# A change to a kernel

A Trainium2 kernel in raw Bass. Each change is traced through the code before it is run; then its result is given, and at the end why.

## The inputs

From the reference program:

~~~python
D_MODEL = 1024
BATCH = 1
SEQ = 128
DEPTH = 4
DEC_BATCH = 1
DEC_SEQ = 256
PAST_LEN = 128
GRID_W = 64
N_MIXERS = 3
N_ATTN_LAYERS = (DEPTH + 2) // 3
N_CONV_LAYERS = (DEPTH + 1) // 3
N_HGRN_LAYERS = DEPTH // 3
N_MOD = 9
N_NORMS = 6
D_FF = 2816
FFN_RES = 0.5
ATTN_HEADS = 16
ATTN_KV_HEADS = 4
ATTN_GROUPS = ATTN_HEADS // ATTN_KV_HEADS
HEAD_DIM = 64
ATTN_DIM = ATTN_HEADS * HEAD_DIM
WINDOW = 128
BLOCK = 128
ATTN_SCALE = HEAD_DIM ** -0.5
ROPE_BASE = 10000.0
ROPE_PAIRS_PER_AXIS = HEAD_DIM // 4
CONV_WIDTH = 3
HGRN_HEADS = 8
HGRN_DK = 128
HGRN_DV = D_MODEL // HGRN_HEADS
HGRN_FD = HGRN_HEADS * HGRN_DK
CHUNK = 16
EPS = 1e-6
kernel_name = 'hybrid_diffusion_prefix_trunk_step'
_drawn_inputs = setup_inputs
def setup_inputs(seed: int = 0) -> dict:
    key = jax.random.key(seed)
    ks = jax.random.split(key, 24)
    nrm = lambda k, shape, s: jax.random.normal(k, shape, jnp.float32) * s
    D = D_MODEL
    qkv_dim = ATTN_DIM + 2 * ATTN_KV_HEADS * HEAD_DIM
    return {
        'x_prompt': nrm(ks[0], (BATCH, SEQ, D), 1.0),
        'x_sample': nrm(ks[1], (DEC_BATCH, DEC_SEQ, D), 1.0),
        'cache_k': nrm(ks[2], (DEC_BATCH, N_ATTN_LAYERS, PAST_LEN, ATTN_KV_HEADS, HEAD_DIM), 1.0),
        'cache_v': nrm(ks[3], (DEC_BATCH, N_ATTN_LAYERS, PAST_LEN, ATTN_KV_HEADS, HEAD_DIM), 1.0),
        'state_hgrn': nrm(ks[4], (DEC_BATCH, N_HGRN_LAYERS, 2, HGRN_HEADS, HGRN_DK, HGRN_DV), 0.5),
        'c': nrm(ks[5], (DEC_BATCH, D), 1.0),
        'c_ctx': nrm(ks[6], (D,), 1.0),
        'w_ada': nrm(ks[7], (DEPTH, D, N_MOD * D), 0.5 * D ** -0.5),
        'b_ada': nrm(ks[8], (DEPTH, N_MOD * D), 0.01),
        'norm_g': 1.0 + nrm(ks[9], (DEPTH, N_NORMS, D), 0.05),
        'w_ffn_in': nrm(ks[10], (DEPTH, 2, D, 2 * D_FF), D ** -0.5),
        'w_ffn_out': nrm(ks[11], (DEPTH, 2, D_FF, D), D_FF ** -0.5),
        'w_attn_qkv': nrm(ks[12], (N_ATTN_LAYERS, D, qkv_dim), D ** -0.5),
        'w_attn_o': nrm(ks[13], (N_ATTN_LAYERS, ATTN_DIM, D), ATTN_DIM ** -0.5),
        'attn_sink': nrm(ks[14], (N_ATTN_LAYERS, ATTN_HEADS), 1.0),
        'w_conv_in': nrm(ks[15], (N_CONV_LAYERS, D, 3 * D), D ** -0.5),
        'conv_w': nrm(ks[16], (N_CONV_LAYERS, CONV_WIDTH, D), CONV_WIDTH ** -0.5),
        'conv_b': nrm(ks[17], (N_CONV_LAYERS, D), 0.01),
        'w_conv_out': nrm(ks[18], (N_CONV_LAYERS, D, D), D ** -0.5),
        'w_hgrn_in': nrm(ks[19], (N_HGRN_LAYERS, D, 3 * HGRN_FD + 2 * D), D ** -0.5),
        'hgrn_lb': nrm(ks[20], (2, DEPTH, HGRN_FD), 1.0),
        'hgrn_norm_g': 1.0 + nrm(ks[21], (N_HGRN_LAYERS, HGRN_DV), 0.05),
        'w_hgrn_out': nrm(ks[22], (N_HGRN_LAYERS, D, D), D ** -0.5),
    }
def setup_inputs(seed=0):
    import zlib
    import numpy as np
    out = dict(_drawn_inputs(seed))
    spreads = {}
    factors = {'state_hgrn': 8.0, 'attn_sink': 8.0, 'conv_b': 22.205, 'hgrn_norm_g': 17.066}
    for name, (base, spread) in spreads.items():
        noise = np.random.default_rng([zlib.crc32(name.encode()), seed]).standard_normal(out[name].shape)
        drawn = base * np.exp(spread * noise) if base else spread * noise
        out[name] = jnp.asarray(drawn.astype(out[name].dtype))
    for name, factor in factors.items():
        out[name] = (out[name] * factor).astype(out[name].dtype)
    return out
~~~

## The kernel

This version passes the check below. Parts that the changes do not touch are left out, as marked.

~~~python
from contextlib import ExitStack
import numpy as np
import concourse.bass as bass
from concourse import mybir
F32 = mybir.dt.float32
F32R = mybir.dt.float32r
I32 = mybir.dt.int32
ALU = mybir.AluOpType
ACT = mybir.ActivationFunctionType
AX_X = mybir.AxisListType.X
P = 128
D = 1024
# ... lines 13 to 15 left out
NT = T // P
DEPTH = 4
D_FF = 2816
FC = D_FF // P
# ... lines 20 to 33 left out
def host_constants():
# ... lines 35 to 58 left out
    attn = np.concatenate([rot, dup.reshape(P, -1), duprot.reshape(P, -1), cos, sin * sign,
# ... lines 60 to 68 left out
    return {"k_base": base, "k_attn": np.ascontiguousarray(attn), "k_masks": masks.reshape(P, -1)}
# ... lines 70 to 74 left out
def build(nc, ins, outs, n_sub=12):
    W = ins
    sub_kind = ["ffn", "attn", "ffn", "ffn", "conv", "ffn", "ffn", "hgrn", "ffn", "ffn", "attn", "ffn"][:n_sub]
    N_SUB = len(sub_kind)
# ... lines 79 to 82 left out
    def at_a(f):
        return 0 if f == 0 else 3 * f - 1 if f <= FC - 3 else 56 + 2 * (f - FC + 3)
    def at_b(f):
        return at_a(f) + 1
    def at_o(f):
        return 3 * f + 4 if f < FC - TAIL else 3 * FC - TAIL + f - (FC - TAIL)
    def ffn_blocks(s):
        layer, f = s // 3, (s % 3) // 2
        w_in, w_out = W["w_ffn_in"][layer, f], W["w_ffn_out"][layer, f]
        mine = [None] * (3 * FC)
        for c in range(FC):
            mine[at_a(c)] = col_block(w_in, c * P)
            mine[at_b(c)] = col_block(w_in, D_FF + c * P)
            mine[at_o(c)] = row_block(w_out, c)
        return [], mine
    def mixer_blocks(s):
        if sub_kind[s] == "attn":
            w_in, w_out = W["w_attn_qkv"][s // 9], W["w_attn_o"][s // 9]
            mine = [Phase(s, "qkv", 3, lambda i, j: col_block(w_in, (4 * i + j) * P))]
        elif sub_kind[s] == "conv":
            w_in, w_out = W["w_conv_in"][0], W["w_conv_out"][0]
            mine = [Phase(s, "conv_z", 4, lambda i, j: col_block(w_in, (2 * i + j // 2) * P + D + (j % 2) * D)),
                    Phase(s, "conv_g", 2, lambda i, j: col_block(w_in, (4 * i + j) * P))]
        else:
            w_in, w_out = W["w_hgrn_in"][0], W["w_hgrn_out"][0]
            mine = [Phase(s, name, 2, lambda i, j, n=n: col_block(w_in, (4 * i + j) * P + n * D))
                    for n, name in enumerate(("hgrn_q", "hgrn_v", "hgrn_ff", "hgrn_fb", "hgrn_g"))]
        return mine, [ph.src(i, j) for ph in mine for i in range(ph.groups) for j in range(4)] + [
            row_block(w_out, c) for c in range(DC)]
    phases, blocks, first_block, in_blocks, use_end, uses = [], [], [], [], [], [0] * 4
    for s in range(N_SUB):
        mine, srcs = ffn_blocks(s) if sub_kind[s] == "ffn" else mixer_blocks(s)
        first_block.append(len(blocks))
        at = len(blocks)
        for ph in mine:
            ph.block0, ph.use0 = at, list(uses)
            at += 4 * ph.groups
            uses = [u + ph.groups for u in uses]
        in_blocks.append(at - len(blocks))
        use_end.append(list(uses))
        phases.append(mine)
        blocks += srcs
    first_block.append(len(blocks))
    def n_blocks(s):
# ... lines 127 to 144 stand in the diff
        return [(u, 2 * (f % FOLD_F) + n) for n in range(2)] if u < u1 else []
    direct_units, used_before, slab_number, slab_freed, fold_number = {}, {}, {}, {}, {}
    used, directs, folds, taken = 4, 2, 0, []
    for s in range(N_SUB):
        for u in range(*units_of[s]):
            direct_units[u], used_before[u] = directs, used
            for k in range(DC):
                slab_number[u, k] = len(taken)
                if sub_kind[s] == "ffn":
                    folds += 2
                    fold_number[u, k] = folds
                    taken.append(("fold", folds))
                else:
                    taken.append(("half", used + 1 + k // (DC // 2)))
            directs += sub_kind[s] != "ffn"
            used += 1 if sub_kind[s] == "ffn" else 2
    fold_number_units = {u for u, k in fold_number}
    def turns_of(s):
        return {p + MIX_TURN: h // 2 for p, h in gaps_of(s).items() if h % 2 == 1}
    def ada_src(u, k):
        return W["w_ada"][u // N_MOD, k * P:(k + 1) * P, (u % N_MOD) * D:(u % N_MOD + 1) * D]
    def mod_cols(u):
        return slice(u * DC, (u + 1) * DC)
    def norm_col(s, post):
        return (s // 3 * N_NORMS + (s % 3) * 2 + post) * DC
    at = [16544]
    end_of_sbuf = 229344
    def place(name, shape, dt, offset=None):
        size = int(np.prod(shape[1:])) * 4
        size = (size + 31) // 32 * 32
        if offset is None:
            offset = at[0]
            at[0] += size
            assert at[0] <= end_of_sbuf, (name, at[0])
        return nc.alloc_sbuf_tensor_at(name, shape, dt, offset=offset)
    def pool_of(*spans):
        spans = [list(x) for x in spans]
        def put(name, shape, dt=F32):
            size = (int(np.prod(shape[1:])) * 4 + 31) // 32 * 32
            for sp in spans:
                if sp[0] + size <= sp[1]:
                    sp[0] += size
                    return place(name, shape, dt, sp[0] - size)
# ... lines 188 to 244 left out
    a_read, b_read, h2_hi_made, h2_lo_made = sem("a_read"), sem("b_read"), sem("h2_hi_made"), sem("h2_lo_made")
# ... lines 246 to 249 left out
    ada_turned, mods_made = sem("ada_turned"), sem("mods_made")
    s_ready, g_ready, cols_step = sem("s_ready"), sem("g_ready"), sem("cols_step")
# ... lines 252 to 256 left out
    hf_low, hf_high = sem("hf_low"), sem("hf_high")
    h_low_made, h_high_made, h_lo_made = sem("h_low_made"), sem("h_high_made"), sem("h_lo_made")
# ... lines 259 to 264 left out
    def stores_until(s):
        return 2 * sub_kind[:s].count("attn")
    def need(eng, signal, n):
        if n > 0:
            eng.wait_ge(signal, n)
# ... lines 270 to 371 left out
    def sp_core_start(sp, s):
        if sub_kind[s] == "attn":
# ... lines 374 to 381 left out
        elif sub_kind[s] == "hgrn":
            sp_hgrn_start(sp, s)
    def sp_core(sp, s):
        if sub_kind[s] == "attn":
# ... lines 386 to 389 left out
        elif sub_kind[s] == "hgrn":
            sp_hgrn_core(sp, s)
    def pe_core(pe, s):
# ... lines 393 to 395 left out
        if sub_kind[s] == "hgrn":
            pe_hgrn_core(pe, s)
        if sub_kind[s] != "attn":
# ... lines 399 to 474 left out
    def act_mix(act, ph, i, half):
# ... lines 476 to 486 left out
        elif ph.kind.startswith("hgrn"):
            act_hgrn_mix(act, ph, i, half)
    def act_core(act, s):
        A = nc.scalar.activation
        if sub_kind[s] == "hgrn":
            act_hgrn_core(act, s)
        if sub_kind[s] != "attn":
# ... lines 494 to 525 left out
    def dve_mix(dve, ph, i, half):
# ... lines 527 to 555 left out
        elif ph.kind.startswith("hgrn"):
            dve_hgrn_mix(dve, ph, i, half)
    def dve_core(dve, s):
        V = nc.vector
        if sub_kind[s] == "hgrn":
            dve_hgrn_core(dve, s)
        if sub_kind[s] != "attn":
# ... lines 563 to 615 left out
    def gp_mix(gp, ph, i):
        G = nc.gpsimd
        if ph.kind == "conv_g":
            for j in range(4):
                c = 4 * i + j
                gp.wait_ge(mix_hi_made, DC * mixer_number(ph.s) + c + 1)
                G.tensor_tensor(o_lo[:, c, :], tmp[:, j, :], o_hi[:, c, :].bitcast(F32),
                                ALU.subtract).then_inc(o_lo_made, 1)
    def gp_core(gp, s):
        G = nc.gpsimd
        if sub_kind[s] == "hgrn":
            gp_hgrn_core(gp, s)
        if sub_kind[s] != "attn":
            return
        a = attn_number(s)
        gp.wait_ge(attn_in, 16 * 5 * (a + 1))
        G.tensor_scalar(sink8[:, :], sink[:, :], 1.0 / SCALE, None, ALU.mult).then_inc(sink8_made, 1)
        for r in range(ROPE):
            gp.wait_ge(rope_rot, ROPE * a + r + 1)
            if r < KVH:
                gp.wait_ge(k_dup_copied, KVH * a + r + 1)
# ... lines 637 to 647 left out
    def sp_hgrn_core(sp, s):
        sp.wait_ge(sig_made, 4 * HG)
        sp.wait_ge(mods_made, units_end[s])
# ... lines 651 to 664 left out
    def pe_hgrn_core(pe, s):
        mm = nc.tensor.matmul
        pe.wait_ge(mods_made, units_end[s])
# ... lines 668 to 774 left out
    def act_hgrn_core(act, s):
# ... lines 776 to 780 left out
        act.wait_ge(mods_made, units_end[s])
# ... lines 782 to 926 left out
    def gp_hgrn_core(gp, s):
        G = nc.gpsimd
        mi = mixer_number(s)
        gp.wait_ge(mods_made, units_end[s])
        def body(i):
            for z in range(2):
                gp.wait_ge(k_init[z], 2 * i + 2)
                G.tensor_tensor(hg_ks[z][:, :], hg_kr[z][:, 0, :], hg_kr[z][:, 1, :], ALU.add).then_inc(k_step[z], 1)
            for lv in range(LEVELS):
                for z in range(2):
                    if lv == 0:
                        gp.wait_ge(q_step[z], Q_STEPS * i + 1)
                    gp.wait_ge(scr_done[z], SCORE_STEPS * i + 2 + lv)
                    gp.wait_ge(k_step[z], K_STEPS * i + 1 + 2 * lv)
# ... lines 941 to 946 left out
                    else:
                        gp.wait_ge(t_step[z], T_STEPS * i + 1 + lv)
# ... lines 949 to 954 left out
            for z in range(2):
                gp.wait_ge(var_read[z], i + 1)
                G.tensor_tensor(hg_r[z][:, 4:4 + NT], hg_r[z][:, 0:NT], m_half, ALU.pow).then_inc(root_made[z], 1)
            for z in range(2):
                gp.wait_ge(mix_hi_made, DC * mi + 2 * i + z + 1)
# ... lines 960 to 977 left out
    def _(sp):
        def load_block(b):
            need(sp, w_lo_made, b - RAW + 1)
# ... lines 981 to 997 left out
        def read_gains(s):
            sp.wait_ge(g_written, 16 * (s + 1))
            need(sp, og_made, 2 * NT * s)
            src = g_dram[s:s + 1].rearrange("s g c p -> s (g c p)").to_broadcast([P, 2 * D])
            sp.dma_start(g_rows[:, :, :].rearrange("p g d -> p (g d)"), src).then_inc(g_landed, 16)
        def sub_layer(s):
            b0 = first_block[s]
            slabs = {}
            if sub_kind[s] == "ffn":
                for f in range(FC):
# ... lines 1008 to 1013 left out
            for b in range(n_blocks(s)):
# ... lines 1015 to 1018 left out
                if sub_kind[s] == "ffn":
# ... lines 1020 to 1023 left out
            if sub_kind[s] != "ffn":
# ... lines 1025 to 1056 left out
    def _(pe):
# ... lines 1058 to 1068 left out
        def first_blocks(s, banks):
            b0, n = first_block[s], 2 * NT * (s + 1)
            for pair in range(DC // 2):
                pe.wait_ge(h_low_made if pair < 2 else h_high_made, n - 1 + pair % 2)
                for j, bank in enumerate(banks):
                    if pair == 0:
                        pe.wait_ge(w_lo_made, b0 + j + 1)
                    for k in (2 * pair, 2 * pair + 1):
                        for w in (w_hi, w_lo):
                            mm(psum[bank][:, 0:T], w[:, (b0 + j) % RING, k * P:(k + 1) * P], h_hi[:, k, :],
                               start=(k == 0 and w is w_hi), stop=False)
# ... lines 1080 to 1091 left out
            for n in range(2):
                last = mm(psum[2 * t + n][:, :], lo[:, tokens(t)], w_hi[:, b % RING, columns(n)], start=False,
                          stop=closes)
            return last
        def moving_out(s, c):
            if sub_kind[s] == "ffn":
                return h2_hi[:, c % H2, :], h2_lo[:, c % H2, :]
            return o_hi[:, c, :], o_lo[:, c, :]
        def out_ready(s, c):
            if sub_kind[s] == "ffn":
                pe.wait_ge(h2_lo_made, FC * ffn_number(s) + c + 1)
            else:
                pe.wait_ge(o_lo_made, DC * mixer_number(s) + c + 1 + CREDIT)
        def out_block(s, c, b, between=None):
            pe.wait_ge(w_lo_made, b + 1)
            out_ready(s, c)
            hi, lo = moving_out(s, c)
            for t in range(NT):
                last = out_tile(b, t, hi, lo, c == 0, False)
                if t == 1 and between is not None:
                    between()
            last.then_inc(block_done, 1)
        def turn_normed(e, t):
            for half in range(2):
                pe.wait_ge(hn_made, 2 * (NT * e + t) + half + 1)
                for k in range(4 * half, 4 * half + 4):
                    last = nc.tensor.transpose(psum[2 * t + half][:, k % 4 * P:(k % 4 + 1) * P],
                                               hn[:, t % 2, k * P:(k + 1) * P], ident)
                last.then_inc(hn_turned, 1)
        def out_tail(s, chunks, b):
            e = s + 1
            for t in range(NT):
                for n, c in enumerate(chunks):
                    if t == 0:
                        pe.wait_ge(w_lo_made, b + n + 1)
                        out_ready(s, c)
                    hi, lo = moving_out(s, c)
                    last = out_tile(b + n, t, hi, lo, False, n == TAIL - 1)
                    if t == NT - 1:
                        last.then_inc(block_done, 1)
                        if n == 0 and e < N_SUB:
                            turn_normed(e, 0)
                if t < NT - 1:
# ... lines 1135 to 1141 stand in the diff
                for q in range(4):
                    last = mm(psum[bank][32 * q:32 * q + 32, 0:ADA_COLS], cond[:, k, :],
                              slab(n)[:, q * ADA_COLS:(q + 1) * ADA_COLS], start=(n == 0), stop=(n == DC // 2 - 1),
                              tile_position=(0, 32 * q))
            last.then_inc(ada_used, 1)
        def fold_up(u, bank):
            pe.wait_ge(fold_made, fold_number[u, DC - 1])
            for g in range(2):
                for q in range(4):
                    last = mm(psum[bank][32 * q:32 * q + 32, 0:ADA_COLS], pick[:, g, :],
                              fold[:, g, q * ADA_COLS:(q + 1) * ADA_COLS], start=(g == 0), stop=(g == 1),
                              tile_position=(0, 32 * q))
            last.then_inc(ada_used, 1)
        def ada_turn(u, bank):
            if u in fold_number_units:
                pe.wait_ge(rows_copied, u + 1)
            else:
                pe.wait_ge(rows_made, direct_units.get(u, u) + 1)
            for c in range(2):
                out = psum[bank][:, 0:16].rearrange("p (q c g) -> p c q g", c=2, g=2)[:, c]
                last = mm(out, ada_rows[:, c * P:(c + 1) * P], sel, start=True, stop=True)
            last.then_inc(ada_turned, 1)
        def slab_landed(half):
            def slab(n):
                number = slab_number[half // 2, half % 2 * (DC // 2) + n]
                pe.wait_ge(ada_landed[number % (DC // 2)], 16 * (number // (DC // 2) + 1))
                return ada_raw[:, number % (DC // 2), :]
            return slab
        def ffn(s):
            b0, n0 = first_block[s], FC * ffn_number(s)
            folds = folds_of(s)
            for f in range(FC):
                if f == 0:
                    first_blocks(s, (6, 7))
                else:
                    pe.wait_ge(a_read, n0 + f)
                    in_block(b0 + at_a(f), 6)
                    pe.wait_ge(b_read, n0 + f)
                    in_block(b0 + at_b(f), 7)
                unit = folds.get(f)
                turn = None
                if unit is not None:
                    pe.wait_ge(a_read, n0 + f + 1)
                    fold_up(unit, 6)
                    turn = lambda u=unit: ada_turn(u, 6)
                if 1 <= f <= FC - TAIL:
                    out_block(s, f - 1, b0 + at_o(f - 1), turn)
                if unit is not None:
                    pe.wait_ge(mods_made, unit + 1)
            out_tail(s, range(FC - TAIL, FC), b0 + at_o(FC - TAIL))
        def mixer(s):
            b0, n_in = first_block[s], in_blocks[s]
            gaps, turns = gaps_of(s), turns_of(s)
            for p in range(n_in):
                if p == 1:
                    first_blocks(s, (0, 1))
                elif p > 1:
                    ph = [x for x in phases[s] if x.block0 <= b0 + p][-1]
                    pe.wait_ge(bank_free[p % 4], ph.use0[p % 4] + (b0 + p - ph.block0) // 4 + 1)
# ... lines 1201 to 1214 stand in the diff
                    pe.wait_ge(bank_free[x], use_end[s][x] + 1)
                pe.wait_ge(mods_made, units_end[s])
            elif sub_kind[s] == "hgrn":
                for z in range(2):
                    pe.wait_ge(st_copied[z], PAIRS + 1)
            for c in range(DC - TAIL):
                out_block(s, c, b0 + n_in + c)
            out_tail(s, range(DC - TAIL, DC), b0 + n_in + DC - TAIL)
        def turn(n, source, rows):
            bank = n % 4
            if n >= 4:
                pe.wait_ge(turn_copied_v if n % 2 == 0 else turn_copied_a, (n - 4) // 2 + 1)
            nc.tensor.transpose(psum[bank][:, 0:rows], source, base_k[0:rows, 0:rows]).then_inc(turn_done, 1)
        pe.wait_ge(consts_in, 16)
        pe.wait_ge(vec_in, 16 * 11)
        for n, rows in enumerate(VEC_ROWS):
            turn(n, vin[0:rows, n, :], rows)
        pe.wait_ge(turn_copied_v, 3)
        pe.wait_ge(turn_copied_a, 3)
        for t in range(NT):
            turn_normed(0, t)
        pe.wait_ge(cond_made, 3)
        for half in range(4):
            if half % 2 == 1:
                pe.wait_ge(rows_copied, half // 2 + 1)
            elif half > 0:
                pe.wait_ge(rows_made, half // 2)
            def slab(n, half=half):
                pe.wait_ge(ada_first_in[4 * half + n], 16)
                return ada_first[4 * half + n]
            ada_half(half, 6, slab)
            if half % 2 == 1:
                need(pe, mods_made, half // 2)
                ada_turn(half // 2, 7)
        pe.wait_ge(mods_made, 2)
        pe.wait_ge(picks_set, 3)
        for s in range(N_SUB):
            if sub_kind[s] == "ffn":
                ffn(s)
            else:
                mixer(s)
    @blk.scalar
    def _(act):
        A = nc.scalar.activation
        def split(b):
            if b >= len(blocks):
                return
            act.wait_ge(raw_landed[b % RAW], 16 * (b // RAW + 1))
            need(act, block_done, b - RING + 1)
            A(w_hi[:, b % RING, :], raw[:, b % RAW, :], ACT.Copy).then_inc(w_hi_made, 1)
        def ada_copy(half, bank):
            u = half // 2
            act.wait_ge(ada_used, used_before.get(u, 2 * u) + 1)
            need(act, ada_turned, u)
            A(ada_rows[:, :], psum[bank][:, 0:ADA_COLS], ACT.Copy).then_inc(rows_copied, 1)
        def ffn(s):
            b0, n0 = first_block[s], FC * ffn_number(s)
            folds = folds_of(s)
            split_to = 6
            for f in range(FC):
                for b in range(split_to, at_a(f) + 6):
                    split(b0 + b)
                split_to = max(split_to, at_a(f) + 6)
                act.wait_ge(block_done, b0 + at_a(f) + 1)
                need(act, b_read, n0 + f - 1)
                A(tmp[:, f % 2, :], psum[6][:, 0:T], ACT.Silu).then_inc(a_read, 1)
                split(b0 + split_to)
                split_to += 1
                if f in folds:
                    ada_copy(2 * folds[f], 6)
            for b in range(split_to, n_blocks(s) + 2):
                split(b0 + b)
        def mixer(s):
            b0, n_in = first_block[s], in_blocks[s]
            gaps = gaps_of(s)
            for ph in phases[s]:
                if ph.kind == "hgrn_q":
                    act_lower_bound(act)
                for i in range(ph.groups):
                    for half in range(2):
                        act_mix(act, ph, i, half)
                        p = ph.block0 - b0 + 4 * i + 2 * half
                        split(b0 + p + 6)
# ... lines 1298 to 1304 stand in the diff
        def out_squares(e, t):
            s = e - 1
            if t < NT - 1:
                act.wait_ge(acc_done, (NT - 1) * s + t + 1)
            else:
                act.wait_ge(block_done, first_block[e])
            for n in range(2):
                if n == 1:
                    act.wait_ge(og_made, 2 * (NT * s + t) + 1)
                number = square_number(e, t, n, False)
                act.wait_ge(squares_made, number - 2)
                A(junk[number % 3], psum[2 * t + n][:, :], ACT.Square, scale=1.0 / 32,
                  accum_out=o_ss[:, 2 * t + n:2 * t + n + 1]).then_inc(squares_made, 1)
        def y_squares(e, t):
            for n in range(2):
                if e == 0:
                    act.wait_ge(x_in, 32)
                else:
                    act.wait_ge(y_made, 2 * (NT * (e - 1) + t) + n + 1)
                number = square_number(e, t, n, True)
                need(act, squares_made, number - 2)
                A(junk[number % 3], y[:, t, columns(n)], ACT.Square, scale=1.0 / 32,
                  accum_out=y_ss[:, 2 * t + n:2 * t + n + 1]).then_inc(squares_made, 1)
        def modulate(e, t, half):
            act.wait_ge(hn_turned, 2 * (NT * e + t) + half + 1)
            act.wait_ge(s_ready, e + 1)
            if t == NT - 1 and half == 0:
                act.wait_ge(h_low_made, 2 * NT * (e + 1))
            g = group_of(t)
            for k in range(4 * half, 4 * half + 4):
                last = A(hf[:, t, k, :], psum[2 * t + half][:, k % 4 * P:(k % 4 + 1) * P], ACT.Identity,
                         bias=mod[:, 3 * e * DC + k, g:g + 1], scale=s_cols[:, k, g:g + 1])
            last.then_inc(hf_high if half else hf_low, 1)
        def boundary(e):
            if e > 0:
                out_squares(e, 0)
                y_squares_after(e, 0)
                out_squares(e, 1)
                if e < N_SUB:
                    modulate(e, 0, 0)
                y_squares_after(e, 1)
# ... lines 1346 to 1351 stand in the diff
                    modulate(e, 2, 1)
                    modulate(e, 2, 0)
            else:
                for t in range(NT):
                    y_squares(e, t)
                ada_copy(0, 6)
                split(0)
                ada_copy(2, 6)
                split(1)
                for t in range(NT - 1):
                    modulate(e, t, 0)
                    modulate(e, t, 1)
                modulate(e, 2, 1)
                modulate(e, 2, 0)
            if e < N_SUB:
                for b in range(2, 6):
                    split(first_block[e] + b)
        def y_squares_after(e, t):
            if e < N_SUB:
                y_squares(e, t)
        def turn_copy(n, dst, src):
            act.wait_ge(turn_done, n + 1)
            A(dst, src, ACT.Copy).then_inc(turn_copied_a, 1)
        for n, dst in ((1, b_cols[:, 128:256]), (3, g_cols[:, 0:128]), (5, misc[:, :])):
            turn_copy(n, dst, psum[n % 4][:, 0:VEC_ROWS[n]])
        act.wait_ge(turn_copied_a, 3)
        act.wait_ge(cond_made, 1)
        A(cond[:, :, 0], misc[:, CX:CX + DC], ACT.Silu).then_inc(cond_made, 1)
        A(cond[:, :, 1], misc[:, CC:CC + DC], ACT.Silu).then_inc(cond_made, 1)
        for s in range(N_SUB):
            boundary(s)
            if sub_kind[s] == "ffn":
                ffn(s)
            else:
                mixer(s)
        boundary(N_SUB)
    @blk.vector
    def _(dve):
        V = nc.vector
        def split(b):
            if b >= len(blocks):
                return
            dve.wait_ge(w_hi_made, b + 1)
            V.tensor_tensor(w_lo[:, b % RING, :], raw[:, b % RAW, :], w_hi[:, b % RING, :].bitcast(F32),
                            ALU.subtract).then_inc(w_lo_made, 1)
        def ada_add(half, bank):
            u = half // 2
            dve.wait_ge(ada_used, used_before.get(u, 2 * u) + 2)
            dve.wait_ge(rows_copied, u + 1)
            V.tensor_tensor(ada_rows[:, :], psum[bank][:, 0:ADA_COLS], ada_rows[:, :], ALU.add).then_inc(rows_made, 1)
# ... lines 1402 to 1410 left out
                else:
                    dve.wait_ge(fold_made, fold_number[u, k] - 3 + g)
                    V.scalar_tensor_tensor(out=acc, in0=slab, scalar=c, in1=acc, op0=ALU.mult,
                                           op1=ALU.add).then_inc(fold_made, 1)
        def mod_add(u, bank):
            dve.wait_ge(ada_turned, u + 1)
            bias = b_cols[:, mod_cols(u)].unsqueeze(2).to_broadcast([P, DC, 2])
            V.tensor_tensor(mod[:, mod_cols(u), :], psum[bank][:, 0:16].rearrange("p (c g) -> p c g", g=2), bias,
                            ALU.add).then_inc(mods_made, 1)
        def ffn(s):
            b0, n0 = first_block[s], FC * ffn_number(s)
            folds = folds_of(s)
            split_to = 6
            for f in range(FC):
                for b in range(split_to, at_a(f) + 7):
                    split(b0 + b)
                split_to = max(split_to, at_a(f) + 7)
                dve.wait_ge(a_read, n0 + f + 1)
                dve.wait_ge(block_done, b0 + at_b(f) + 1)
                need(dve, h2_lo_made, n0 + f - 1)
                V.tensor_tensor(tmp[:, 2 + f % 2, :], psum[7][:, 0:T], tmp[:, f % 2, :], ALU.mult).then_inc(b_read, 1)
                dve.wait_ge(b_read, n0 + f + 1)
                if f >= H2:
                    dve.wait_ge(block_done, b0 + at_o(f - H2) + 1)
                V.tensor_copy(h2_hi[:, f % H2, :], tmp[:, 2 + f % 2, :]).then_inc(h2_hi_made, 1)
                if f in folds:
                    mod_add(folds[f], 6)
                for u, k in slabs_at(s, f):
                    fold_slab(u, k)
            for b in range(split_to, n_blocks(s) + 2):
                split(b0 + b)
        def mixer(s):
            b0, n_in = first_block[s], in_blocks[s]
            gaps, turns = gaps_of(s), turns_of(s)
            for ph in phases[s]:
                if ph.kind == "hgrn_q":
                    dve_lower_bound(dve)
                for i in range(ph.groups):
                    for half in range(2):
                        dve_mix(dve, ph, i, half)
                        p = ph.block0 - b0 + 4 * i + 2 * half
                        split(b0 + p + 6)
# ... lines 1453 to 1461 stand in the diff
        def variance(ss, var, t, made):
            V.tensor_scalar(var[:, t:t + 1], ss[:, 2 * t:2 * t + 1], EPS, ss[:, 2 * t + 1:2 * t + 2], ALU.add,
                            ALU.add).then_inc(made, 1)
        def gated(e, t, halves):
            s = e - 1
            if t < NT - 1:
                dve.wait_ge(acc_done, (NT - 1) * s + t + 1)
            else:
                dve.wait_ge(block_done, first_block[e])
            dve.wait_ge(g_landed, 16 * e)
            for n in halves:
                if n == 0:
                    dve.wait_ge(squares_made, square_number(e, t, 0, False) + 1)
                V.tensor_tensor(og[:, t % 2, columns(n)], psum[2 * t + n][:, :], g_rows[:, group_of(t), columns(n)],
                                ALU.mult).then_inc(og_made, 1)
        def out_variance(e, t):
            dve.wait_ge(squares_made, square_number(e, t, 1, False) + 1)
            variance(o_ss, o_var_t, t, o_var_made)
        def residual(e, t):
            dve.wait_ge(og_made, 2 * (NT * (e - 1) + t) + 2)
            dve.wait_ge(o_r_made, NT * (e - 1) + t + 1)
            for n in range(2):
                V.scalar_tensor_tensor(out=y[:, t, columns(n)], in0=og[:, t % 2, columns(n)],
                                       scalar=o_r[:, t:t + 1], in1=y[:, t, columns(n)], op0=ALU.mult,
                                       op1=ALU.add).then_inc(y_made, 1)
        def y_variance(e, t):
            dve.wait_ge(squares_made, square_number(e, t, 1, True) + 1)
            variance(y_ss, y_var_t, t, y_var_made)
        def normed(e, t):
            dve.wait_ge(y_r_made, NT * e + t + 1)
            need(dve, y_made, 2 * (NT * (e - 1) + t) + 2 if e > 0 else 0)
            need(dve, hn_turned, 2 * (NT * e + t) - 2)
            for n in range(2):
                V.tensor_scalar(hn[:, t % 2, columns(n)], y[:, t, columns(n)], y_r[:, t:t + 1], None,
                                ALU.mult).then_inc(hn_made, 1)
        def hi_of(e, t, half):
            dve.wait_ge(hf_high if half else hf_low, NT * e + t + 1)
            ks = slice(4 * half, 4 * half + 4)
            V.tensor_copy(h_hi[:, ks, tokens(t)], hf[:, t, ks, :]).then_inc(h_high_made if half else h_low_made, 2)
        def hi_last(e, half):
            t, g = NT - 1, group_of(NT - 1)
            dve.wait_ge(hn_turned, 2 * (NT * e + t) + half + 1)
            dve.wait_ge(s_ready, e + 1)
            if half == 1:
                dve.wait_ge(hf_high, NT * e + t + 1)
            for k in range(4 * half, 4 * half + 4):
                last = V.tensor_scalar(h_hi[:, k, tokens(t)], psum[2 * t + half][:, k % 4 * P:(k % 4 + 1) * P],
                                       s_cols[:, k, g:g + 1], mod[:, 3 * e * DC + k, g:g + 1], ALU.mult, ALU.add)
                if k % 2 == 1:
                    last.then_inc(h_high_made if half else h_low_made, 1)
        def lo_last(e, half):
            t, ks = NT - 1, slice(4 * half, 4 * half + 4)
            dve.wait_ge(hf_high if half else hf_low, NT * e + t + 1)
            dve.wait_ge(h_high_made if half else h_low_made, 2 * NT * (e + 1))
            V.tensor_tensor(h_lo[:, ks, tokens(t)], hf[:, t, ks, :], h_hi[:, ks, tokens(t)].bitcast(F32),
                            ALU.subtract).then_inc(h_lo_last, 1)
        def boundary(e):
            if e == 0:
                for t in range(NT):
                    y_variance(e, t)
                for t in range(NT):
                    normed(e, t)
                for u in range(2):
                    ada_add(2 * u + 1, 6)
                    mod_add(u, 7)
                    split(u)
                for t in range(NT - 1):
                    hi_of(e, t, 0)
                    hi_of(e, t, 1)
                hi_last(e, 0)
                hi_last(e, 1)
                lo_last(e, 1)
                lo_last(e, 0)
            elif e < N_SUB:
                gated(e, 0, (1, 0))
                out_variance(e, 0)
                residual(e, 0)
                y_variance(e, 0)
                normed(e, 0)
                gated(e, 1, (1, 0))
                out_variance(e, 1)
                residual(e, 1)
                hi_of(e, 0, 0)
                y_variance(e, 1)
                gated(e, 2, (1,))
                normed(e, 1)
                gated(e, 2, (0,))
                out_variance(e, 2)
                residual(e, 2)
# ... lines 1551 to 1556 stand in the diff
                hi_last(e, 1)
                lo_last(e, 1)
                lo_last(e, 0)
            else:
                for t in range(NT):
                    gated(e, t, (1, 0))
                    out_variance(e, t)
                    residual(e, t)
            if e < N_SUB:
                for b in range(2, 6):
                    split(first_block[e] + b)
        def turn_copy(n, dst, src):
            dve.wait_ge(turn_done, n + 1)
            V.tensor_copy(dst, src).then_inc(turn_copied_v, 1)
        V.memset(cond[:, :, :], 0.0).then_inc(cond_made, 1)
        V.memset(ones[:, :], 1.0).then_inc(consts_set, 1)
        V.memset(pick[:, :, :], 0.0).then_inc(picks_set, 1)
        dve.wait_ge(picks_set, 1)
        for g in range(2):
            V.memset(pick[:, g, g:g + 1], 1.0).then_inc(picks_set, 1)
        V.memset(m_half, -0.5).then_inc(consts_set, 1)
        for x in range(4):
            dve.sem_inc(bank_free[x], 1)
        for n, dst in ((0, b_cols[:, 0:128]), (2, b_cols[:, 256:288]), (4, g_cols[:, 128:192])):
            turn_copy(n, dst, psum[n % 4][:, 0:VEC_ROWS[n]])
        dve.wait_ge(turn_copied_v, 2)
        dve.wait_ge(turn_copied_a, 1)
        for s in range(N_SUB):
            boundary(s)
            if sub_kind[s] == "ffn":
                ffn(s)
            else:
                mixer(s)
        boundary(N_SUB)
    @blk.gpsimd
    def _(gp):
        G = nc.gpsimd
        cols_n = [0]
        def scale_gains(s):
            gp.wait_ge(mods_made, 3 * s + 2)
            g = g_cols[:, norm_col(s, 0):norm_col(s, 0) + DC].unsqueeze(2).to_broadcast([P, DC, 2])
            n = cols_n[0] = cols_n[0] + 1
            G.tensor_tensor(s_cols[:, :, :], mod[:, mod_cols(3 * s + 1), :], g, ALU.mult).then_inc(cols_step, 1)
            gp.wait_ge(cols_step, n)
            G.tensor_tensor(s_cols[:, :, :], s_cols[:, :, :], g, ALU.add).then_inc(s_ready, 1)
        def out_gains(s):
            gp.wait_ge(mods_made, 3 * s + 3)
            need(gp, g_written, 16 * s)
            g = g_cols[:, norm_col(s, 1):norm_col(s, 1) + DC].unsqueeze(1).to_broadcast([P, 2, DC])
            m = mod[:, mod_cols(3 * s + 2), :].rearrange("p c g -> p g c")
            if s % 3 == 1:
                G.tensor_tensor(g_out[:, :, :], m, g, ALU.mult).then_inc(g_ready, 1)
                return
            n = cols_n[0] = cols_n[0] + 1
            G.tensor_tensor(g_out[:, :, :], m, g, ALU.mult).then_inc(cols_step, 1)
            gp.wait_ge(cols_step, n)
            G.tensor_scalar(g_out[:, :, :], g_out[:, :, :], 0.5, None, ALU.mult).then_inc(g_ready, 1)
        def gains(s):
            out_gains(s)
            if s + 1 < N_SUB:
                scale_gains(s + 1)
        def out_root(e, t):
            gp.wait_ge(o_var_made, NT * (e - 1) + t + 1)
            G.tensor_tensor(o_r[:, t:t + 1], o_var_t[:, t:t + 1], m_half[:, 0:1], ALU.pow).then_inc(o_r_made, 1)
        def y_root(e, t):
            gp.wait_ge(y_var_made, NT * e + t + 1)
            G.tensor_tensor(y_r[:, t:t + 1], y_var_t[:, t:t + 1], m_half[:, 0:1], ALU.pow).then_inc(y_r_made, 1)
        def lo_half(e, t, half):
            gp.wait_ge(h_high_made if half else h_low_made, 2 * (NT * e + t) + 2)
            ks = slice(4 * half, 4 * half + 4)
            G.tensor_tensor(h_lo[:, ks, tokens(t)], hf[:, t, ks, :], h_hi[:, ks, tokens(t)].bitcast(F32),
                            ALU.subtract).then_inc(h_lo_made, 1)
        def boundary(e):
            if e == 0:
                for t in range(NT):
                    y_root(e, t)
                scale_gains(0)
                for t in range(NT - 1):
                    lo_half(e, t, 0)
                    lo_half(e, t, 1)
            elif e < N_SUB:
                for t in range(NT):
                    out_root(e, t)
                    y_root(e, t)
                gp.wait_ge(h_high_made, 2 * NT * e + 4)
                for t in range(NT - 1):
# ... lines 1643 to 1647 left out
        def ffn(s):
            n0 = FC * ffn_number(s)
            for f in range(FC):
                if f == FC - TAIL:
                    gains(s)
                gp.wait_ge(h2_hi_made, n0 + f + 1)
                G.tensor_tensor(h2_lo[:, f % H2, :], tmp[:, 2 + f % 2, :], h2_hi[:, f % H2, :].bitcast(F32),
                                ALU.subtract).then_inc(h2_lo_made, 1)
        def mixer(s):
            for ph in phases[s]:
                if ph.kind == "conv_g":
                    gains(s)
                for i in range(ph.groups):
                    gp_mix(gp, ph, i)
            if sub_kind[s] != "conv":
                gains(s)
            gp_core(gp, s)
        gp.sem_inc(o_lo_made, CREDIT)
        gp.wait_ge(turn_copied_a, 2)
        gp.wait_ge(turn_copied_v, 3)
        gp.wait_ge(consts_set, 2)
        for s in range(N_SUB):
            boundary(s)
            if sub_kind[s] == "ffn":
                ffn(s)
# ... lines 1673 to 1695 left out
~~~

## The check

Each version is built for the chip and then run in the instruction-level simulator with its race detector on. The run must end, and the outputs must be finite and agree with the reference within bounds. A version can fail by a data race, a semaphore race, a deadlock, NaN or inf, wrong values, a read of memory that it has not written, or a refusal by the build. The simulator fills memory that was never written with NaN and refuses most reads of bytes that still belong to an earlier tile.

## Change 1, to the kernel above

~~~diff
--- before.py
+++ after.py
@@ -127,18 +127,21 @@
         return first_block[s + 1] - first_block[s]
     def ffn_number(s):
         return sub_kind[:s].count("ffn")
-    units_of = {0: (2, 6), 1: (6, 8), 2: (8, 12), 3: (12, 16), 4: (16, 17), 5: (17, 21), 6: (21, 25), 7: (25, 26),
-                8: (26, 30), 9: (30, 34), 10: (34, 36), 11: (36, 36)}
+    units_of = {0: (2, 7), 1: (7, 8), 2: (8, 13), 3: (13, 17), 4: (17, 17), 5: (17, 22), 6: (22, 26), 7: (26, 26),
+                8: (26, 31), 9: (31, 36), 10: (36, 36), 11: (36, 36)}
     units_end = [units_of[s][1] for s in range(12)]
-    FOLD_F = 4
-    MIX_GAPS = {"attn": [1, 4, 6, 9], "conv": [5, 11], "hgrn": [5, 11]}
+    FOLD_F, FFN_UNITS = 4, 4
+    MIX_GAPS = {"attn": [2, 4], "conv": [], "hgrn": []}
     MIX_TURN = 2
     def gaps_of(s):
         u0, u1 = units_of[s]
         return {p: 2 * u0 + n for n, p in enumerate(MIX_GAPS[sub_kind[s]][:2 * (u1 - u0)])}
     def folds_of(s):
         u0, u1 = units_of[s]
-        return {FOLD_F * (u - u0 + 1): u for u in range(u0, u1)}
+        return {FOLD_F * (u - u0 + 1): u for u in range(u0, min(u1, u0 + FFN_UNITS))}
+    def late_fold(s):
+        u0, u1 = units_of[s]
+        return u0 + FFN_UNITS if sub_kind[s] == "ffn" and u1 - u0 > FFN_UNITS else None
     def slabs_at(s, f):
         u0, u1 = units_of[s]
         u = u0 + f // FOLD_F
@@ -1135,7 +1138,14 @@
                     last.then_inc(acc_done, 1)
             if e < N_SUB:
                 turn_normed(e, 1)
+                if late_fold(s) is not None:
+                    pe.wait_ge(a_read, FC * ffn_number(e))
+                    pe.wait_ge(b_read, FC * ffn_number(e))
+                    fold_up(late_fold(s), 6)
+                    ada_turn(late_fold(s), 7)
                 turn_normed(e, 2)
+                if late_fold(s) is not None:
+                    pe.wait_ge(mods_made, late_fold(s) + 1)
         def ada_half(half, bank, slab):
             for n in range(DC // 2):
                 k = (half % 2) * (DC // 2) + n
@@ -1201,14 +1211,14 @@
                     in_block(b0 + p, p % 4)
                 if p in turns:
                     pe.wait_ge(mods_made, turns[p])
-                    ada_turn(turns[p], 5)
+                    ada_turn(turns[p], 7)
                 if p in gaps:
                     half = gaps[p]
                     if half % 2 == 0:
                         pe.wait_ge(rows_made, direct_units[half // 2])
                     else:
                         pe.wait_ge(rows_copied, half // 2 + 1)
-                    ada_half(half, 4, slab_landed(half))
+                    ada_half(half, 6, slab_landed(half))
             pe_core(pe, s)
             if sub_kind[s] == "conv":
                 for x in range(4):
@@ -1298,7 +1308,7 @@
                         split(b0 + p + 7)
                         for q in (p, p + 1):
                             if q in gaps and gaps[q] % 2 == 0:
-                                ada_copy(gaps[q], 4)
+                                ada_copy(gaps[q], 6)
             act_core(act, s)
             for c in range(DC - TAIL):
                 split(b0 + n_in + c + 6)
@@ -1346,6 +1356,8 @@
                 out_squares(e, 2)
                 if e < N_SUB:
                     modulate(e, 0, 1)
+                    if late_fold(e - 1) is not None:
+                        ada_copy(2 * late_fold(e - 1), 6)
                     y_squares_after(e, 2)
                     modulate(e, 1, 0)
                     modulate(e, 1, 1)
@@ -1453,9 +1465,9 @@
                         split(b0 + p + 7)
                         for q in (p, p + 1):
                             if q in gaps and gaps[q] % 2 == 1:
-                                ada_add(gaps[q], 4)
+                                ada_add(gaps[q], 6)
                             if q in turns:
-                                mod_add(turns[q], 5)
+                                mod_add(turns[q], 7)
             dve_core(dve, s)
             for c in range(DC - TAIL):
                 split(b0 + n_in + c + 6)
@@ -1551,6 +1563,8 @@
                 hi_of(e, 0, 1)
                 y_variance(e, 2)
                 normed(e, 2)
+                if late_fold(e - 1) is not None:
+                    mod_add(late_fold(e - 1), 7)
                 hi_of(e, 1, 0)
                 hi_of(e, 1, 1)
                 hi_last(e, 0)
~~~

### Trace

**Step 1, the diff by hunk.**
- Tables: `units_of`, `units_end`, `FFN_UNITS = 4`, `MIX_GAPS` (attn `[2, 4]`, conv and hgrn empty), `folds_of` capped at four units, new `late_fold`.
- PE `out_tail`: between `turn_normed(e, 1)` and `turn_normed(e, 2)`, `fold_up` into bank 6 and `ada_turn` into bank 7. After turn 2, a wait on `mods_made`.
- PE mixer: `ada_turn` moves from bank 5 to 7, `ada_half` from 4 to 6.
- ACT mixer: `ada_copy` reads bank 6. ACT boundary: new `ada_copy` of the late unit from bank 6.
- DVE mixer: `ada_add` reads bank 6, `mod_add` bank 7. DVE boundary: new `mod_add(late, 7)` after `normed(e, 2)`.
- The GPSIMD code is unchanged, but its waits on `mods_made` now meet a different schedule.

**Step 2, the tables by hand.** The ffn sub-layers 0, 2, 5, 8 and 9 have five units, 3 and 6 have four. Mixer 1 has unit 7; mixers 4, 7 and 10 have none. `late_fold` gives 6, 12, 21, 30 and 35. `at_o(17)=55`, `at_a(19)=56`, `at_a(20)=58`, so TAIL is 4 and FC-TAIL is 18. Folds land at f = 4, 8, 12, 16. `slabs_at` yields the fifth unit at f = 16..19, so all eight slabs are folded before the boundary. `used` still adds one per ffn unit and PE issues them in unit order, so `ada_used` counts agree: units 2..6 have `used_before` 4..8, unit 7 has 9.

**Step 3, late fold on banks 6 and 7, e = 1.** PE waits `a_read` and `b_read` at 22, so the ACT read of bank 6 and the DVE read of bank 7 are finished. `fold_up(6, 6)` brings `ada_used` to 9. ACT waits for `used_before+1` = 9, and `ada_turned` 6, and copies; `rows_copied` becomes 7. `ada_turn(6, 7)` waits for 7. `mod_add(6, 7)` waits `ada_turned` 7 and makes `mods_made` 7. PE then waits for 7 before any later use of banks 6 and 7. The banks are closed by `pe.wait_ge(mods_made, late_fold(s) + 1)`.

**Step 4, does the boundary deadlock?** ACT reaches the copy after `modulate(1, 0, 1)`, which needs `hn_turned` from turn 0 and `s_ready` 2. The latter needs `mods_made` 5, and six exist before the late unit. For e = 3, 6, 9, 10 the needs are 11, 20, 29, 32 against 12, 21, 30, 35 available. PE reaches `fold_up` after `hn_made` of `normed(e, 1)`, which DVE issues before `residual(e, 2)`. DVE waits at `mod_add` on PE and ACT, neither of which waits on a later DVE instruction. No cycle.

**Step 5, mixer 1.** Gaps are {2: 14, 4: 15}, turns {6: 7}. Half 14 needs `rows_made` 2, present since the start. `ada_copy` waits `ada_used` 10 and gives `rows_copied` 8; half 15 waits for 8 before it rewrites bank 6. `ada_add` waits `ada_used` 11 and gives `rows_made` 3, which `ada_turn(7, 7)` needs. DVE adds after the mix of blocks 4 and 5, both issued by PE before p = 6. This is sound on the printed lines. The slab loads of SP are left out.

**Step 6, are the modulation values there in time?** `gains(s)` in ffn runs at f = 18 and needs 3s+5. For s = 0, 2, 5, 8 that is 5, 11, 20, 29, all reached at f = 12; for s = 3, 6, 9 it is 14, 23, 32, reached at f = 4. Mixers 1, 4, 7, 10 need 8, 17, 26, 35: reached.

**Step 7, does anything else hang on those waits being late?** `scale_gains(s + 1)` overwrites the single buffer `s_cols`. Its readers at boundary e are ACT `modulate` (`scale=s_cols[:, k, g:g + 1]`) and DVE `hi_last`. Its only wait before the first write is `gp.wait_ge(mods_made, 3 * s + 2)`, with s the next sub-layer. Before the change, conv sub-layer 4 had units (16, 17). `scale_gains(5)` needs 17, and the seventeenth increment came from DVE's `mod_add` inside mixer 4. That is after `hi_last(4, ...)` on DVE, and after `lo_last(4, ...)`, which waited for `hf_high` and `hf_low` of ACT's last `modulate`. The wait protected `s_cols`.

**Step 8, after the change, sub-layer 4.** Units 13..16 are finished in ffn 3, at f = 4, 8, 12, 16, so `mods_made` is 17 before boundary 4 starts. GPSIMD in boundary 4 runs the roots, waits `h_high_made` at 2·3·4+4 = 28, and runs its loop over `range(NT - 1)`. Lines 1643 to 1647 are left out. The e = 0 branch and the five-line gap suggest `lo_half` for t = 0 and 1 plus the final else branch. The threshold 28 covers `hi_of` for t = 0 and 1 only; `hi_last(4, 1)` would raise it to 30.

Then `mixer(4)`: `gp_mix` does nothing for `conv_z`, and `gains(4)` precedes the first `conv_g` mix. `out_gains(4)` waits `mods_made` 15 and `g_written` 64, both about sub-layer 3's results, and returns at `s % 3 == 1`. `scale_gains(5)` waits for 17, already met, and writes `s_cols`.

**Step 9, can another line order it?** DVE issues `hi_last(4, 0)` and `hi_last(4, 1)` after `hi_of(4, 1, 1)`. The latter is the signal that lets GPSIMD go on. ACT's `modulate(4, 2, 1)` and `modulate(4, 2, 0)` need PE's `turn_normed(4, 2)`, and the last also waits on `h_low_made` 30. None of these reads signals anything that GPSIMD waits on before the write. The engines run in parallel and synchronise only by semaphores, as the Trainium skill's architecture overview states. Write and reads are unordered.

**Step 10, the same elsewhere.** Mixer 7: `scale_gains(8)` needs 26, reached in ffn 6, and `gp_mix` is empty for hgrn. Mixer 10: `scale_gains(11)` needs 35, reached in ffn 9's folds. Mixer 1 remains protected, since its eighth increment comes in mixer 1. Ffn sub-layers remain protected by `h2_hi_made` at f = 17.

**Step 11, ranking.** The new bank uses close. The unordered overwrite of `s_cols` at sub-layer 4 is present on every schedule as a missing order, and a detector should name it before wrong values are compared. The forecast is a data race between GPSIMD's `scale_gains(5)` and the t = 2 readers of `s_cols`. The only doubt is the hidden tail of GPSIMD's boundary.

Verdict before the run: it fails with a data race (chance of passing: 10 in 100).

### Result

The version failed with a data race.

~~~text
RaceCondition: Single-core race (core 0)
WRITE(s_cols_75) without proper synchronization with prior op READ(s_cols_75) which is DVE instruction #1011, but this WRITE is only synchronized with DVE instructions through #1010.
Prior Instruction I-27854 : DVE TensorScalarPtr wait:S[s_ready]>=5 out=[dt.float32r@h_hi_50_set+256:[[3072, 128], [1, 128]]] in=[dt.float32@bank4_set:[[512, 128], [1, 128]], dt.float32@s_cols_75_set+1:[[16, 128], [1, 1]], dt.float32@mod_69_set+193:[[576, 128], [1, 1]]] op0=AluOpType.mult reverse0=False op1=AluOpType.add reverse1=False apply_transpose=False is_tensor_scalar_addr=False is_scalar_tensor_tensor=False is_tensor_tensor_scan=False negate_second_output=False 
Current Instruction I-32332 :  PL TensorTensor wait:S[mods_made]>=17 out=[dt.float32@s_cols_75_set:[[16, 128], [1, 16]]] in=[dt.float32@mod_69_set+256:[[576, 128], [1, 16]], dt.float32@g_cols_71_set+80:[[192, 128], [1, 8], [0, 2]]] op=AluOpType.mult  update:S[cols_step]++1
~~~

## Trying a fix

Steps 7 to 9 found it: the WRITE waiting `mods_made` >= 17 is `scale_gains(5)`, and DVE #1011, reading bank4 and `s_cols`, is `hi_last(4, 0)`. `scale_gains` must wait for both engines' last readers; placed there, the waits also cover mixers 7 and 10.

~~~diff
--- before.py
+++ after.py
@@ -1609,4 +1609,6 @@
         def scale_gains(s):
             gp.wait_ge(mods_made, 3 * s + 2)
+            need(gp, h_high_made, 2 * NT * s)
+            need(gp, hf_low, NT * s)
             g = g_cols[:, norm_col(s, 0):norm_col(s, 0) + DC].unsqueeze(2).to_broadcast([P, DC, 2])
             n = cols_n[0] = cols_n[0] + 1
~~~

Each boundary adds 6 to `h_high_made`, ending with `hi_last(e, 1)`, and 3 to `hf_low`, ending with ACT's `modulate(e, 2, 0)`. For `scale_gains(5)` the waits are 30 and 15, so every reader is finished. Later increments need the next `s_ready`, so the counts are safe, and no reader waits for this write. The remaining risk is another order, in left-out SP or core lines, that also leaned on the later `mods_made`. Chance of passing: 77 in 100.

The patched version passed the check.

The run confirms the patch: it passed, with `hf_low` and `h_high_made` tested together only; the patched version was not run on a chip. It cures the fault. It gives up the overlap of `scale_gains`, and of what GPSIMD runs after it, with the end of the preceding boundary, and keeps all of the change. No printed place calls for another edit. The run does not prove any hunk of the change alone.

## Why change 1 failed

The rule that decides the case comes from the code and the Trainium skill's architecture overview: engines synchronise only through semaphores, and unsynchronised access to the same memory is a real hazard. Before the change, the seventeenth `mods_made` increment came from `mod_add` inside mixer 4. On DVE that stands after `hi_last` and after `lo_last`, which waits on `hf_high` and `hf_low`. A chip could scale t = 2 with sub-layer 5's gains (not run).

The trace in hindsight. The true cause was reached. Steps 7 to 9 decided it, and they hold. Step 8 guessed the left-out tail of GPSIMD's boundary; the message settles that doubt for DVE, since the write is ordered only through #1010. The ACT reader in step 9 and the mixers 7 and 10 in step 10 are not named by the message. The `hf_low` wait of the patched version covers ACT, and its place inside `scale_gains` covers every s above 0. The bank 6 and 7 moves of steps 3 to 5 stand in the patched version, which passed.

To carry over. When a change produces a counted result earlier, list every wait on that count and check whether it also protected an overwrite of memory that is still read, such as `s_cols`, by following the readers on each engine.
